# A change to a kernel

A Trainium2 kernel in raw Bass. Each change is traced through the code before it is run; then its result is given, and at the end why.

## The inputs

From the reference program:

~~~python
D_MODEL = 1024
BATCH = 1
SEQ = 256
DEPTH = 2
CTX_LEN = 256
GRID_W = 64
HEAD_DIM = 64
D_MIX = D_MODEL
SSD_WIDTH = 3 * D_MIX // 8
SSD_HEADS = SSD_WIDTH // HEAD_DIM
SSD_GROUPS = 2
SSD_STATE = 64
SSD_CHUNK = 128
HYENA_WIDTH = D_MIX // 4
HYENA_ORDER = 2
HYENA_BANDS = 16
HYENA_POS_DIM = 1 + 2 * HYENA_BANDS
HYENA_FILTER_HIDDEN = 64
MLSTM_WIDTH = D_MIX - SSD_WIDTH - HYENA_WIDTH
MLSTM_HEADS = MLSTM_WIDTH // HEAD_DIM
MLSTM_CHUNK = 128
SHORT_CONV = 3
N_GROUPS = 4
EXPERTS_PER_GROUP = 8
N_EXPERTS = N_GROUPS * EXPERTS_PER_GROUP
TOP_K_IN_GROUP = 2
EXPERT_HIDDEN = 256
N_MOD = 6
EPS = 1e-6
SSD_CONV_CH = SSD_WIDTH + 2 * SSD_GROUPS * SSD_STATE
IN_SIZES = (SSD_WIDTH, SSD_CONV_CH, 2 * SSD_HEADS, (HYENA_ORDER + 1) * HYENA_WIDTH,
            2 * MLSTM_WIDTH, MLSTM_WIDTH, MLSTM_WIDTH, 4 * MLSTM_HEADS)
IN_COLS = sum(IN_SIZES)
kernel_name = 'hybrid_ssd_hyena_mlstm_hmoe_dit'
~~~

The reference program's inputs, by name, type and shape:

~~~text
x: float32 [1, 256, 1024]
c: float32 [1, 1024]
ctx: float32 [1, 256, 1024]
c_ctx: float32 [1024]
w_mod: float32 [2, 1024, 6144]
b_mod: float32 [2, 6144]
norm1_w: float32 [2, 1024]
norm2_w: float32 [2, 1024]
w_in: float32 [2, 1024, 3364]
w_out: float32 [2, 1024, 1024]
ssd_conv_w: float32 [2, 3, 640]
ssd_conv_b: float32 [2, 640]
ssd_dt_bias: float32 [2, 2, 6]
ssd_a_log: float32 [2, 2, 6]
ssd_d: float32 [2, 6]
ssd_norm_w: float32 [2, 384]
hy_conv_w: float32 [2, 3, 768]
hy_conv_b: float32 [2, 768]
hy_pos_w1: float32 [2, 33, 64]
hy_pos_b1: float32 [2, 64]
hy_pos_w2: float32 [2, 64, 64]
hy_pos_b2: float32 [2, 64]
hy_pos_w3: float32 [2, 64, 1024]
hy_freq: float32 [2, 64]
hy_decay: float32 [2, 2, 2, 256]
hy_skip: float32 [2, 2, 256]
ml_conv_w: float32 [2, 3, 768]
ml_conv_b: float32 [2, 768]
ml_gate_b: float32 [2, 2, 2, 6]
ml_norm_w: float32 [2, 384]
grp_router_w: float32 [2, 1024, 4]
grp_router_b: float32 [2, 4]
exp_router_w: float32 [2, 1024, 32]
exp_router_b: float32 [2, 32]
moe_w_gate: float32 [2, 4, 8, 1024, 256]
moe_w_up: float32 [2, 4, 8, 1024, 256]
moe_w_down: float32 [2, 4, 8, 256, 1024]
final_norm_w: float32 [1024]
~~~

## The kernel

This version passes the check below. Parts that the changes do not touch are left out, as marked.

~~~python
from contextlib import ExitStack
import itertools
import concourse.bass as bass
from concourse import mybir
import numpy as np
F32 = mybir.dt.float32
U32 = mybir.dt.uint32
I32 = mybir.dt.int32
BF16 = mybir.dt.bfloat16
ALU = mybir.AluOpType
ACT = mybir.ActivationFunctionType
AX = mybir.AxisListType
P = 128
# ... lines 14 to 17 left out
NT = 4
# ... lines 19 to 28 left out
EXPERTS = N_GROUPS * PER_GROUP
# ... lines 30 to 47 left out
ITEM_ROWS = 64
MORE_ITEMS = (MOST_PAIRS - EXPERTS) // ITEM_ROWS
MOST_BLOCKS = -(-NT * P // ITEM_ROWS)
ITEMS = EXPERTS + MORE_ITEMS
# ... lines 52 to 112 left out
    def due(self, name):
        assert self.first or name in self.at, name
        sem, value = self.at.get(name, ("dve_done", 1000))
        return self.sems[sem], value
def build(nc, A, out, at, first):
    tally = Tally(at, first)
    tick, due = tally.tick, tally.due
    with ExitStack() as ctx:
# ... lines 121 to 125 left out
        pe_done, act_done, dve_done = sem("pe_done"), sem("act_done"), sem("dve_done")
# ... lines 127 to 186 left out
        qkT = sb("qkT", 6 * 512)
# ... lines 188 to 260 left out
        tri, iota = hfilt[:, 0:P], hfilt[:, P:2 * P]
        items, pair_no = hfilt[:, 2 * P:2 * P + ITEMS], hfilt[:, 2 * P + ITEMS:2 * P + ITEMS + 2 * NT + 1]
        slot_hot = hyT[:, 0:2 * NT * P].rearrange("p (n s) -> p n s", n=2 * NT)
        item_hot = qkT[:, 0:2 * NT * 2 * ITEMS].rearrange("p (n v i) -> p n v i", n=2 * NT, v=2)
        weight_of = ysum[:, 1216:1264]
# ... lines 266 to 268 left out
        rowsT_v = qkT[:, 0:2 * KB * ITEM_ROWS].rearrange("p (u k n) -> p u k n", u=2, k=KB)
        hid_v = ktok[:, 1024:1024 + 2 * EH].rearrange("p (u n) -> p u n", u=2)
        hidT_v = ysum[:, 768:768 + 4 * ITEM_ROWS].rearrange("p (u f n) -> p u f n", u=2, f=2)
# ... lines 272 to 326 left out
        def gate_parameters(eng, l):
# ... lines 328 to 331 left out
            for d in range(2):
                for copy in range(3):
                    s0, m0 = 32 * d + 8 * copy, 64 + 32 * d + 8 * copy
# ... lines 335 to 364 left out
        def _(sp):
            def weight(name, src, k):
# ... lines 367 to 375 left out
            def modulation(l, n):
                wm = A["w_mod"][l].rearrange("(p k) n -> p k n", k=KB)
                weight(("mod", l, n), wm[:, :, 256 * n:256 * n + 256], KB)
# ... lines 379 to 390 left out
            def inproj_weights(l):
                win = A["w_in"][l].rearrange("(p k) n -> p k n", k=KB)
                early = mods_of_inproj(l)
                for name, c0, n in (("hy", COL_HY, 768), ("qk", COL_QK, 768), ("xbc", COL_XBC, 640),
                                    ("v", COL_V, 384), ("z", COL_Z, 384), ("o", COL_O, 384)):
                    for q in range((n + 255) // 256):
                        w = min(256, n - 256 * q)
                        weight((name, l, q), win[:, :, c0 + 256 * q:c0 + 256 * q + w], KB)
# ... lines 399 to 403 left out
            for l in range(DEPTH):
                t0 = 0 if l == 0 else 2
# ... lines 406 to 449 left out
                for q in range(4):
                    weight(("wout", l, q), wo[:, :, 256 * q:256 * q + 256], KB)
                sp.wait_ge(*due(("hy z", l, 2)))
                for name, dst in (("tri", tri), ("iota", iota), ("items", items), ("pair_no", pair_no)):
# ... lines 454 to 483 left out
                for n in range(len(first), matrices):
                    sp.wait_ge(*due(("used", ("expert", l, behind[n]))))
                    if n == len(first):
                        sp.wait_ge(*due(("more table", l)))
# ... lines 488 to 493 left out
                if l + 1 == DEPTH:
                    sp.wait_ge(*due(("more table", l)))
# ... lines 496 to 538 left out
        def _(pe):
            def product(name, bank=None):
                if bank is None:
                    bank = turn[0] % BANKS
                    turn[0] += 1
                old = occupant.get(bank)
                if old:
                    pe.wait_ge(*due(("read", old)))
                occupant[bank] = name
                at[("bank", name)] = bank
                return banks[bank]
            def made(name, *also):
                return tick("pe_done", ("made", name), *also)
            def mm(o, a, b, s=True, e=True, **k):
                return nc.tensor.matmul(o, a, b, start=s, stop=e, **k)
            def busy(b, n):
                for _ in range(n):
                    mm(b[:, 256:512].rearrange("p (a n) -> p a n", a=2), ident[:, :],
                       ident[:, :].unsqueeze(1).broadcast_to([P, 2, P]))
# ... lines 558 to 563 left out
            def modulation(l, n, bank=None):
# ... lines 565 to 567 left out
                for k in range(KB):
                    g = k % 4
                    last = mm(b[32 * g:32 * g + 32, 0:256], condp_v[:, k, :], w[:, k, :], k < 4, k >= 4)
# ... lines 571 to 578 left out
            def filter_step(l, n, parts=range(4)):
                if n == 0:
                    b = product(("hid1", l))
                    pe.wait_ge(*due((f"hidden{l}_in",)))
                    mm(b[0:FH, 0:L], w1[0:POS, :], feats[0:POS, :]).then_inc(pe_done, made(("hid1", l)))
                elif n == 1:
                    b = product(("hid2", l))
                    if l == 0:
                        busy(b, 7)
                    pe.wait_ge(*due(("sin", l, 0)))
                    mm(b[0:FH, 0:L], w2[0:FH, :], hid_c[0:FH, :]).then_inc(pe_done, made(("hid2", l)))
                elif n == 2:
                    pe.wait_ge(*due((f"taps{l}_in",)))
                    for t in range(2):
                        for e in range(2):
                            b = product(("taps", l, t, e))
                            if (l, t, e) == (0, 0, 0):
                                busy(b, 8)
                            pe.wait_ge(*due(("sin", l, 1)))
                            mm(b[:, :], hid_c[0:FH, t::2], w3[0:FH, 512 * e:512 * e + 512]).then_inc(pe_done, made(("taps", l, t, e)))
                elif n == 3:
                    b = product(("tap rows", l))
                    pe.wait_ge(*due(("tabs", l)))
                    for g in range(4):
                        last = mm(b[32 * g:32 * g + 32, :], ones[:, 0:32], tabs_v[g // 2][:, g % 2, :, :])
                    last.then_inc(pe_done, made(("tap rows", l)))
                elif n == 4:
                    b = product(("tapsum", l))
                    pe.wait_ge(*due(("tap rows in", l)))
                    for i in range(4):
                        last = mm(b[:, i:i + 1], ysum[:, P * i:P * i + P], four[:, 0:1])
                    last.then_inc(pe_done, made(("tapsum", l)))
                else:
                    if l == 0:
                        pe.wait_ge(*due(("dft_in",)))
                    for m in parts:
# ... lines 615 to 618 left out
                        mm(b[:, :], dft_v[:, q, r, :], rhs).then_inc(pe_done, made(("spec", l, m)))
            for l in range(DEPTH):
                t0 = 0 if l == 0 else 2
                n0 = t0 * P
# ... lines 623 to 649 left out
                else:
                    small_columns()
                    blocks = [product(("h1", l, b, 1)) for b in range(4)]
                    busy(blocks[0], 6)
# ... lines 654 to 669 left out
                def gate_sums():
# ... lines 671 to 673 left out
                    for k in range(KB):
                        g = k % 2
                        last = mm(b[64 * g:64 * g + 64, :], wgr_v[:, k, :], hT_v[:, k, :], k < 2, k >= KB - 2)
                    last.then_inc(pe_done, made(("gate sums", l)))
                def gates():
                    for y in range(2):
                        b = product(("gates", l, y))
                        pe.wait_ge(*due(("gate sums in", l)))
                        mm(b[:, :], gsel_v[:, y, :], t2).then_inc(pe_done, made(("gates", l, y)))
                def channel_major(name, blocks, q, lo):
                    pe.wait_ge(*due(("load", (name, l, q))))
                    w = slot((name, l, q), KB)
                    for i in range(min(2, blocks - 2 * q)):
# ... lines 687 to 689 left out
                        for k in range(KB):
# ... lines 691 to 693 left out
                            last = mm(b[:, a0:512], w[:, k, i * P:(i + 1) * P], hT_v[:, k, a0:512],
# ... lines 695 to 702 left out
                def token_major(name, tiles, bank=None):
                    pe.wait_ge(*due(("load", (name, l, 0))))
                    pe.wait_ge(*due(("load", (name, l, 1))))
                    for t in tiles:
                        b = product((name, l, t), bank)
                        for q, (c0, c1) in enumerate(((0, 256), (256, 384))):
                            w = slot((name, l, q), KB)
                            for k in range(KB):
                                last = mm(b[:, c0:c1], hT_v[:, k, t * P:(t + 1) * P], w[:, k, 0:c1 - c0],
# ... lines 712 to 724 left out
                def hyena_spectra(o):
                    for q in range(2):
                        for r in (1, 0):
                            b = product(("zf", l, o, q, r))
                            pe.wait_ge(*due(("zt", l, o)))
                            mm(b[:, n0:512], dft_v[:, q, r, :], zt_v[:, r, n0:512]).then_inc(pe_done, made(("zf", l, o, q, r)))
                def hyena_back(o):
                    if l == 0:
                        pe.wait_ge(*due(("consts_in",)))
                    for c in range(2):
                        b = product(("yt", l, o, c))
                        pe.wait_ge(*due(("yf", l, o)))
                        for s in streams:
                            for r in range(2):
                                for q in range(2):
                                    last = mm(b[:, s * L + r * P:s * L + (r + 1) * P],
# ... lines 741 to 762 left out
                def decay_columns():
                    b = product(("dcb", l))
                    pe.wait_ge(*due(("diag", l)))
                    mm(b[:, :], ones[:, :], MX).then_inc(pe_done, made(("dcb", l)))
                units = [(i, d, i if d == 0 else BACK[i]) for i in range(NT) for d in range(2)]
                def weights_of(u):
                    i, d, c = units[u]
                    if c < t0:
                        return
                    ck = slice(c * P, (c + 1) * P)
                    def segment_rows(n, bank):
                        b = product(("w", l, u, n), bank)
                        mm(b[:, :], ident16[:, :], mask_v[:, d:d + 1, :].broadcast_to([P, 4, P]), True, False)
                        for i4 in range(4):
                            m, h = (4 * n + i4) // 6, (4 * n + i4) % 6
                            last = mm(b[:, i4 * P:(i4 + 1) * P], trio_v[:, 2 * m + d, h:h + 1].broadcast_to([P, P]), RL16[:, ck],
# ... lines 779 to 783 left out
                    for q in range(4):
                        for j in range(2):
                            keys, queries = (qk_v[64 * j:64 * j + 64, 3 + q, ck], qk_v[64 * j:64 * j + 64, q, ck]) if q < 3 else \
                                (xbc_v[64 * j:64 * j + 64, 3, ck], xbc_v[64 * j:64 * j + 64, 4, ck])
                            last = mm(both[j][:, q * P:(q + 1) * P], keys, queries)
# ... lines 789 to 851 left out
                def outputs_of(u):
                    i, d, c = units[u]
                    ck = slice(c * P, (c + 1) * P)
                    if c >= t0:
# ... lines 856 to 858 left out
                        for h in range(HEADS):
                            last = mm(b[:, h * HD:(h + 1) * HD], sc_v[:, u % 2, h // 3, (h % 3) * P:(h % 3 + 1) * P],
                                      xdt[:, h * HD:(h + 1) * HD])
                        last.then_inc(pe_done, made(("ys", l, u)))
                        if i > 0:
                            both = [product(("carried", l, u, j), 5 + j) for j in range(2)]
                            pe.wait_ge(*due(("state", l, u - 2)))
                            for q in range(4):
                                for j in range(2):
                                    r_, n0_, n1_ = slice(64 * j, 64 * j + 64), (195, 260, 325, 0)[q], (260, 325, 390, 195)[q]
                                    last = mm(both[j][:, n0_:n1_], qk_v[r_, q, ck] if q < 3 else xbc_v[r_, 4, ck],
# ... lines 870 to 874 left out
                        for j in range(2):
                            for q in range(3):
                                n0_ = 195 * j + 65 * q
                                last = mm(b[:, n0_:n0_ + 65], sc_v[:, u % 2, 2 + j, q * P:(q + 1) * P], va_v[:, c, 2 * q + j, :])
                        last.then_inc(pe_done, made(("mn", l, u)))
                    if i < NT - 1:
# ... lines 881 to 883 left out
                        for g in range(2):
                            mm(b[64 * g:64 * g + 64, 0:195], xtok_v[:, c, 384 + 64 * g:384 + 64 * g + 64], xde[:, 195 * g:195 * g + 195])
                        for q in range(3):
                            for j in range(2):
                                h = 2 * q + j
                                last = mm(b[64 * j:64 * j + 64, 195 + 65 * q:260 + 65 * q], ktok_v[:, c, h * HD:(h + 1) * HD],
# ... lines 890 to 919 left out
                def gate_rows(n):
                    if n == 1:
                        for s in streams:
                            b = product(("grow", l, n, s))
                            pe.wait_ge(*due(("gate bias", l, n)))
                            for q in range(2):
                                last = mm(b[64 * q:64 * q + 64, :], gate_four[:, 1 - s:2 - s].broadcast_to([P, 64]),
# ... lines 927 to 929 left out
                    for s in streams:
                        for q in range(2):
                            b = product(("grow", l, n, s, q))
                            pe.wait_ge(*due(("gate bias", l, n)))
                            mm(b[:, :], gate_four[:, 1 - s:2 - s].broadcast_to([P, P]),
                               modrow(3 * n + 2)[:, 512 * q:512 * q + 512]).then_inc(pe_done, made(("grow", l, n, s, q)))
                order = MIX_ORDER[l]
                def out_quarter(t, half, q, b):
                    pe.wait_ge(*due(("load", ("wout", l, 2 * half + q))))
                    for tile in (t,) if l or t < 2 else order[2:]:
                        pe.wait_ge(*due(("read", ("ymt", l, tile))))
                    pe.wait_ge(*due(("hy z", l, 2)))
                    w = slot(("wout", l, 2 * half + q), KB)
                    for k in range(KB):
                        mixed_k = hy_v[:, k - 3, :] if k in (3, 4) else yT_v[:, k, :]
                        last = mm(b[:, 256 * q:256 * q + 256], mixed_k[:, t * P:(t + 1) * P], w[:, k, :],
# ... lines 946 to 949 left out
                def normed_columns(t):
                    for half in range(2):
                        b = product(("h2", l, t, half))
                        if t == order[-1] and half == 0:
                            busy(b, (6, 8)[l])
# ... lines 955 to 958 left out
                def router(t):
                    b = product(("router", l, t))
                    if t == order[-1]:
                        busy(b, 3)
                    pe.wait_ge(*due(("h2T", l, t, "act")))
                    pe.wait_ge(*due(("h2T", l, t, "dve")))
                    for k in range(KB):
                        last = mm(b[:, 0:36], hT_v[:, k, t * P:(t + 1) * P], rw_v[:, k, :], k == 0, k == KB - 1)
# ... lines 967 to 973 left out
                def rank_of(b, t):
                    mm(b[:, 32 * t:32 * t + 32], tri, chosen_v[:, t, :], t == t0, t == t0)
                    return mm(b[:, 32 * t + 32:160].rearrange("p (n e) -> p n e", e=32), ones[:, :],
                              chosen_v[:, t:t + 1, :].broadcast_to([P, NT - t, 32]), t == t0, t == NT - 1)
                if l:
                    turn[0] = 0
                    mixed(order[0])
                for n, t in enumerate(order):
                    b = product(("out", l, t, 0))
                    for q in range(2):
                        out_quarter(t, 0, q, b)
                    if n:
                        normed_columns(order[n - 1])
                    elif l == 0:
                        mixed(order[1])
                        gate_rows(0)
                    b = product(("out", l, t, 1))
                    out_quarter(t, 1, 0, b)
                    if n:
                        router(order[n - 1])
                    elif l:
                        mixed(order[1])
                    out_quarter(t, 1, 1, b)
                    if n == 0:
                        if l == 0:
                            mixed(order[2])
                            mixed(order[3])
                        else:
                            gate_rows(0)
                ranks = product(("rank", l))
                pe.wait_ge(*due((f"route{l}_in",)))
                if l == 0:
                    pe.wait_ge(*due(("chosen", l, 0)))
                    for t in range(2):
                        rank_of(ranks, t)
                normed_columns(order[-1])
                router(order[-1])
                pair_bank = product(("pair table", l))
                busy(pair_bank, (6, 9)[l])
                pe.wait_ge(*due(("chosen", l, 2)))
                for t in range(2, NT):
                    last = rank_of(ranks, t)
                last.then_inc(pe_done, made(("rank", l)))
                gate_rows(1)
                b = pair_bank
                busy(b, (5, 6)[l])
                for y in range(2):
                    pe.wait_ge(*due(("pair hot", l, y)))
                    for t in range(t0, NT):
# ... lines 1023 to 1040 stand in the diff
                        last = nc.tensor.transpose(b[:, k * R:(k + 1) * R], rows_v[r0:r0 + R, j % 2, k * P:(k + 1) * P],
                                                   ident[r0:r0 + R, r0:r0 + R])
                    last.then_inc(pe_done, made(("gathered", l, j)))
                def gate_up(j):
                    keys = [("expert", l, 3 * j + y) for y in range(2)]
                    b = product(("gate up", l, j))
                    if j == 0:
                        busy(b, 1)
                    pe.wait_ge(*due(("rowsT", l, j)))
                    for key in keys:
                        pe.wait_ge(*due(("load", key)))
                    for k in range(KB):
                        for y in range(2):
                            last = mm(b[R * y:R * y + R, 0:EH], rowsT_v[:, j % 2, k, :], columns_of(at[("slot", keys[y])], 256 * k, 256),
                                      k == 0, k == KB - 1)
                    last.then_inc(pe_done, made(("gate up", l, j), *[("used", key) for key in keys]))
                def hidden(j):
                    b = product(("hidden", l, j))
                    pe.wait_ge(*due(("hid", l, j)))
                    for f in range(2):
                        last = nc.tensor.transpose(b[:, f * R:(f + 1) * R], hid_v[0:R, j % 2, f::2],
                                                   ident[0:R, 0:R])
                    last.then_inc(pe_done, made(("hidden", l, j)))
                def down(j):
                    key = ("expert", l, 3 * j + 2)
                    b = product(("down", l, j))
                    pe.wait_ge(*due(("load", key)))
                    pe.wait_ge(*due(("hidT", l, j)))
                    s = at[("slot", key)]
                    for f in range(2):
                        for half in range(2):
                            last = mm(b[R * half:R * half + R, :], hidT_v[:, j % 2, f, :],
                                      columns_of(s, 1024 * f + 512 * half, 512), f == 0, f == 1)
                    last.then_inc(pe_done, made(("down", l, j), ("used", key)))
                def late(t):
                    b = [product(("late", l, t, half)) for half in range(2)]
                    pe.wait_ge(*due(("late hot", l)))
                    for n in range(LATE_ITEMS):
                        j = items_now - LATE_ITEMS + n
                        pe.wait_ge(*due(("result", l, j)))
                        for half in range(2):
                            rows = slice(R * half, R * half + R)
                            last = mm(b[half][:, :], late_hot[l][rows, n, t - 2, :], res_v[rows, j % 2, :],
# ... lines 1084 to 1089 stand in the diff
                        pe.wait_ge(*due(("more table", l)))
                        flag = pe.value_load(more_flag[0:1, :], min_val=0, max_val=MORE_ITEMS)
                    if l + 1 < DEPTH and j in FILTER_ITEMS[:5]:
                        filter_step(l + 1, FILTER_ITEMS.index(j))
                    if l + 1 < DEPTH and 0 <= j - FILTER_ITEMS[5] < 2:
                        filter_step(l + 1, 5, (2 * (j - FILTER_ITEMS[5]), 2 * (j - FILTER_ITEMS[5]) + 1))
                    if j + 1 < items_now:
                        gathered(j + 1)
                    if j:
                        down(j - 1)
                    hidden(j)
                down(items_now - 1)
                for t in (2, 3):
                    late(t)
                pe.drain().then_inc(pe_done, tick("pe_done", ("end", "pe", l, "moe")))
                with pe.If(flag != 0):
                    pe.wait_ge(*due(("end", "act", l, "moe")))
                    pe.wait_ge(*due(("end", "dve", l, "moe")))
                    pe.nop().then_inc(more_pe[l], 1)
                    with pe.Fori(0, MORE_ITEMS - EXTRA[l]) as i:
                        pe.wait_ge(more_rows_in[l], i * 16 + 16)
                        for k in range(KB):
                            last = nc.tensor.transpose(banks[k // 4][:, k % 4 * P:(k % 4 + 1) * P],
                                                       rows_v[:, 1, k * P:(k + 1) * P], ident[:, :])
                        last.then_inc(more_pe[l], 1)
                        pe.wait_ge(more_dve[l], i * MORE_DVE[l] + 2)
                        pe.wait_ge(more_weights[l], i * 48 + 48)
                        for k in range(KB):
                            for y in range(2):
                                last = mm(banks[2][R * y:R * y + R, 0:EH], rowsT_v[:, 0, k, :], slot_v(SLOTS + y, KB)[:, k, :],
                                          k == 0, k == KB - 1)
                        last.then_inc(more_pe[l], 1)
                        pe.wait_ge(more_dve[l], i * MORE_DVE[l] + 3)
                        for f in range(2):
                            last = nc.tensor.transpose(banks[3][:, f * P:(f + 1) * P], hid_v[:, 0, f::2],
                                                       ident[:, :])
                        last.then_inc(more_pe[l], 1)
                        pe.wait_ge(more_dve[l], i * MORE_DVE[l] + 4)
                        for f in range(2):
                            for half in range(2):
                                last = mm(banks[4][R * half:R * half + R, :], hidT_v[:, 0, f, :],
                                          slot_v(SLOTS + 2, 2)[:, f, 512 * half:512 * half + 512], f == 0, f == 1)
                        last.then_inc(more_pe[l], 1)
                    pe.wait_ge(more_dve[l], (MORE_ITEMS - EXTRA[l]) * MORE_DVE[l])
        def consumer(who, eng, sem_name):
            done = tally.sems[sem_name]
# ... lines 1136 to 1138 left out
            def bank(name):
                return banks[at[("bank", name)]]
# ... lines 1141 to 1147 left out
        def _(pool):
# ... lines 1149 to 1168 left out
            for l in range(DEPTH):
                t0 = 0 if l == 0 else 2
# ... lines 1171 to 1182 left out
                R, items_now = ITEM_ROWS, EXPERTS + EXTRA[l]
# ... lines 1184 to 1190 left out
                for j in range(items_now):
# ... lines 1192 to 1195 left out
                    if j == 0:
                        pool.wait_ge(*due(("pair table", l)))
                    if j == 5:
                        pool.wait_ge(*due(("more table", l)))
# ... lines 1200 to 1204 left out
                    if late == 0:
                        pool.wait_ge(*due(("late hot", l)))
# ... lines 1207 to 1228 left out
        def _(act):
# ... lines 1230 to 1264 left out
            for l in range(DEPTH):
                t0 = 0 if l == 0 else 2
                n0 = t0 * P
# ... lines 1268 to 1400 left out
                def segments(u):
                    i, d, c = units[u]
                    if c < t0:
                        return
                    if u >= 2 and units[u - 2][2] >= t0:
# ... lines 1406 to 1545 left out
                R = ITEM_ROWS
# ... lines 1547 to 1549 left out
                for j in range(items_now):
# ... lines 1551 to 1554 left out
                    if j == 5:
                        act.wait_ge(*due(("more table", l)))
# ... lines 1557 to 1577 left out
        def _(dve):
# ... lines 1579 to 1587 left out
            def copy(o, a, *names):
                step(V.tensor_copy(o, a), *names)
# ... lines 1590 to 1598 left out
            copy(ident16[:, :], ident[:, :])
# ... lines 1600 to 1608 left out
                    step(V.tensor_reduce(modc_v[:, l, m, 4 * half:4 * half + 4, :], parts, AX.X, ADD), ("read", name))
# ... lines 1610 to 1631 left out
            def filter_step(l, n, parts=range(2)):
                if n < 2:
                    two_pi = 2 * np.pi
                    c1 = 6.28125
                    c2 = float(np.float32(two_pi - c1))
                    c3 = float(np.float32(two_pi - c1 - c2))
# ... lines 1638 to 1658 left out
                elif n == 3:
                    dve.wait_ge(*due(("made", ("tap rows", l))))
                    copy(ysum[:, 0:512], bank(("tap rows", l))[:, :], ("read", ("tap rows", l)), ("tap rows in", l))
# ... lines 1662 to 1668 left out
                else:
                    for q in parts:
# ... lines 1671 to 1673 left out
                        copy(high, bank(odd)[:, :], ("read", odd))
                        tt(low, bank(even)[:, :], high, ADD)
                        tt(high, *((high, bank(even)[:, :]) if q else (bank(even)[:, :], high)), SUB, ("read", even))
            for l in range(DEPTH):
                t0 = 0 if l == 0 else 2
                n0 = t0 * P
                streams = range(0 if l == 0 else 1, 2)
                def modulators(n):
                    stt(ab_v[:, 2 * n, :, :], modc_v[:, l, 3 * n + 1, :, :], 1.0,
                        nw_v[:, n, :].unsqueeze(2).broadcast_to([P, KB, 2]), ADD, MUL)
                    copy(ab_v[:, 2 * n + 1, :, :], modc_v[:, l, 3 * n, :, :], ("ab", l, n))
                def small_columns():
                    dve.wait_ge(*due(("made", ("pcol", l))))
                    b = bank(("pcol", l))
                    copy(pcol[:, 0:78], b[:, 0:78], ("read", ("pcol", l)))
# ... lines 1689 to 1798 left out
                for blk in range(6):
# ... lines 1800 to 1804 left out
                    conv("hy", blk, hy_v, 20, 38, 6, t0 // 2, *([("hy z", l, 0)] if blk == 1 else []))
# ... lines 1806 to 1811 left out
                if l == 0:
                    dve.wait_ge(*due(("consts_in",)))
                    copy(mask16[:, :], ysum[:, 1024:1024 + 2 * P])
                dve.wait_ge(*due(("made", ("gate sums", l))))
                copy(t2, bank(("gate sums", l))[:, :], ("read", ("gate sums", l)), ("gate sums in", l))
                conv("qk", 0, qk_v, 44, 62, 6, t0 // 2)
# ... lines 1818 to 1827 left out
                conv("qk", 1, qk_v, 44, 62, 6, t0 // 2)
# ... lines 1829 to 1839 left out
                def cumulative_rows():
# ... lines 1841 to 1844 left out
                    copy(RL[s_, :], CUM[s_, :])
                    ts(RS[s_, :], CUM[s_, :], -1.0, None, MUL, None)
                    copy(ND[s_, :], SP[s_, :])
                    tt(RS[m_, :], RS[m_, :], CUM[m_, :], SUB)
                def running_maxima():
                    step(V.memset(t2[m_, :], 0.0))
                    copy(t2[64:96, P::P], CUM[64:96, P - 1:511:P])
                    for a, z in ((127, 128), (511, 0), (383, 384)):
                        copy(t2[96:128, a:a + 1], CUM[96:128, z:z + 1])
# ... lines 1854 to 1858 left out
                def scan_exponents():
# ... lines 1860 to 1864 left out
                    copy(U[s_, :], CUM[s_, :])
                    for c in range(NT):
                        ts(U[m_, c * P:(c + 1) * P], RL[m_, c * P:(c + 1) * P], mc[m_, c:c + 1], None, ADD, None)
                    for m in range(2):
                        copy(small[64 * m:64 * m + 32, 8:12], RL[64 * m:64 * m + 32, P - 1::P])
                        copy(small[64 * m + 32:64 * m + 64, 8:12], RL[64 * m + 32:64 * m + 64, 0::P])
                    tt(MX[m_, :], MX[m_, :], CUM[m_, :], ADD, ("g4", l))
                filtered(0)
                for blk in range(2, 4):
                    conv("qk", blk, qk_v, 44, 62, 6, t0 // 2 if blk < 3 else 0)
# ... lines 1875 to 1887 left out
                for blk in range(2, 5):
                    conv("xbc", blk, xbc_v, 0, 15, 5, t0 // 2 if blk == 4 else 0)
# ... lines 1890 to 1896 left out
                copy(RL16, RL)
                stt(RL, RL16, tcol[:, 4:5], RL, MUL, ADD)
                copy(RL16, RL)
# ... lines 1900 to 1902 left out
                for m in range(2):
                    copy(last_ex[64 * m:64 * m + 32, :], EX[64 * m:64 * m + 32, P - 1::P])
                    copy(last_ex[64 * m + 32:64 * m + 64, :], EX[64 * m + 32:64 * m + 64, 0::P])
# ... lines 1906 to 1910 left out
                def scores(u, m):
                    i, d, c = units[u]
                    if c < t0:
# ... lines 1914 to 1926 left out
                def prep(u):
                    i, d, c = units[u]
                    if u:
# ... lines 1930 to 1932 left out
                        elif pc >= t0:
# ... lines 1934 to 1944 left out
                def ssd_sums(u):
                    i, d, c = units[u]
                    if c >= t0:
# ... lines 1948 to 1955 left out
                def carried_sums(u):
                    i, d, c = units[u]
                    if c >= t0:
# ... lines 1959 to 1969 left out
                def ml_sums(u):
                    i, d, c = units[u]
                    if c >= t0:
# ... lines 1973 to 1977 left out
                        else:
                            copy(sums, own, ("read", ("mn", l, u)))
# ... lines 1980 to 1992 left out
                def next_state(u):
                    i, d, c = units[u]
                    if i < NT - 1:
                        dve.wait_ge(*due(("made", ("st", l, u))))
                        b, s = bank(("st", l, u))[:, 0:390], state_v[:, d, :]
                        if i == 0:
                            copy(s, b, ("read", ("st", l, u)), ("state", l, u))
# ... lines 2000 to 2151 left out
                nt = NT - t0
                taken = [0]
                def room(n):
                    taken[0] += n
                    return ktok[:, taken[0] - n:taken[0]]
                dve.wait_ge(*due((f"route{l}_in",)))
                rank, blk, item = (room(nt * 32).rearrange("p (t n) -> p t n", t=nt) for _ in range(3))
                both = room(2 * nt * 32).rearrange("p (y t n) -> p y t n", y=2, t=nt)
                more, upto, first_of, base = room(32), room(32), room(32), room(32)
                slot_of, item_of, experts_of = room(2 * NT), room(2 * NT), room(MORE_ITEMS)
                slot_v2, item_v2 = (a.rearrange("p (y t) -> p y t", y=2) for a in (slot_of, item_of))
                step(V.memset(experts_of, 0.0))
                ts(base, items[:, 0:32], -1.0, EXPERTS - 1.0, MUL, ADD)
                dve.wait_ge(*due(("made", ("rank", l))))
                b = bank(("rank", l))
                ranks, count = b[:, 32 * t0:P].rearrange("p (t n) -> p t n", n=32), b[:, P:P + 32]
                ts(blk, ranks, 0.5 - ITEM_ROWS / 2, BLOCK_MAGIC, ADD, ADD)
                ts(blk, blk, BLOCK_MAGIC, None, SUB, None)
                tt(rank, ranks, blk, SUB)
                ts(more, count, -0.5 - ITEM_ROWS / 2, BLOCK_MAGIC, ADD, ADD, ("read", ("rank", l)))
                ts(more, more, BLOCK_MAGIC, 0.0, SUB, MAX)
                step(V.tensor_tensor_scan(upto, ones[:, 0:32], more, 0.0, MUL, ADD))
                tt(first_of, upto, more, SUB)
                stt(base, first_of, 1.0 / ITEM_ROWS, base, MUL, ADD)
                stt(item, blk, 1.0 / ITEM_ROWS, base.unsqueeze(1).broadcast_to([P, nt, 32]), MUL, ADD)
                stt(item, blk, 0.5, item, ALU.is_gt, MUL)
                tt(item, item, items[:, 0:32].unsqueeze(1).broadcast_to([P, nt, 32]), ADD)
                for val, to in ((rank, slot_v2), (item, item_v2)):
                    tt(both, val.unsqueeze(1).broadcast_to([P, 2, nt, 32]), masks[:, :, t0:, :], MUL)
                    step(V.tensor_reduce(to[:, :, t0:], both, AX.X, ADD))
                def wide(a, n, width):
                    return a[:, n].unsqueeze(2).broadcast_to([P, nt, width])
                def hot(y):
                    return slice(y * NT + t0, y * NT + NT)
                for y in range(2):
                    tt(slot_hot[:, hot(y), :], iota.unsqueeze(1).broadcast_to([P, nt, P]), wide(slot_of, hot(y), P), ALU.is_equal)
                    tt(item_hot[:, hot(y), 0, :], items.unsqueeze(1).broadcast_to([P, nt, ITEMS]), wide(item_of, hot(y), ITEMS),
                       ALU.is_equal)
                    tt(item_hot[:, hot(y), 1, :], item_hot[:, hot(y), 0, :], wide(pair_no, hot(y), ITEMS), MUL, ("pair hot", l, y))
                dve.wait_ge(*due(("made", ("pair table", l))))
                pair, later = room(ITEMS), room(ITEMS)
                ts(pair, bank(("pair table", l))[:, 0:ITEMS], NOWHERE, None, ADD, None, ("read", ("pair table", l)))
                ts(later, pair, NT * P - 0.5, -1.0 * NT * P, ALU.is_gt, MUL)
                tt(token_of[:, 0:ITEMS], later, pair, ADD, ("item tables", l))
                ts(pair, pair, 2.0, None, MUL, None)
                tt(pair_of[:, 0:ITEMS], pair, pair_no[:, 2 * NT:2 * NT + 1].broadcast_to([P, ITEMS]), ADD, ("pair table", l))
                dve.wait_ge(*due(("r4", l)))
                step(V.tensor_reduce(gsum[:, t0:], ge_v[:, t0:], AX.X, ADD))
                stt(den[:, t0:], e2[:, t0:], 1.0, gsum[:, t0:], ADD, MUL)
                step(V.reciprocal(den[:, t0:], den[:, t0:]))
# ... lines 2202 to 2209 stand in the diff
                numbers = items[:, 0:MORE_ITEMS].unsqueeze(2).broadcast_to([P, MORE_ITEMS, 32])
                def over(a):
                    return a.unsqueeze(1).broadcast_to([P, MORE_ITEMS, 32])
                for a in (first_of, upto):
                    ts(a, a, 1.0 / ITEM_ROWS, None, MUL, None)
                tt(each, numbers, over(first_of), ALU.is_ge)
                def more_table():
                    tt(also, numbers, over(upto), ALU.is_lt)
                    tt(each, each, also, MUL)
                    tt(each, each, over(items[:, 0:32]), MUL)
                    step(V.tensor_reduce(experts_of, each, AX.X, ADD))
                    copy(more_expert, experts_of)
                    ts(upto[:, 31:32], upto[:, 31:32], -1.0 * EXTRA[l], 0.0, ADD, MAX)
                    copy(more_flag, upto[:, 31:32], ("more table", l))
                R2, items_now = ITEM_ROWS, EXPERTS + EXTRA[l]
                def rows_columns(j):
                    if j >= 2:
                        dve.wait_ge(*due(("made", ("gate up", l, j - 2))))
                    name = ("gathered", l, j)
                    dve.wait_ge(*due(("made", name)))
                    copy(rowsT_v[:, j % 2, :, :], bank(name)[:, :].rearrange("p (k n) -> p k n", k=KB),
                         ("read", name), ("rowsT", l, j))
                def gated_halves(j):
                    if j >= 2:
                        dve.wait_ge(*due(("scattered", l, j - 2)))
                    name = ("down", l, j)
                    dve.wait_ge(*due(("made", name)))
                    if l and j == 0:
                        dve.wait_ge(*due(("grow in", l, 1, 1)))
                    stt(res_v[:, j % 2, :], bank(name)[:, :], weight_of[:, j:j + 1], gate_halves[1] if l else row_gate[:, j % 2, :],
                        MUL, MUL, ("read", name), ("result", l, j))
                def row_gates(j):
                    if j == 0:
                        for s in range(2):
                            dve.wait_ge(*due(("grow in", l, 1, s)))
                    ts(row_gate[:, j % 2, :], gate_halves[0], context_of[:, j:j + 1], None, MUL, None)
                    stt(row_gate[:, j % 2, :], gate_halves[1], latent_of[:, j:j + 1], row_gate[:, j % 2, :], MUL, ADD)
                def late_rows():
                    late = slice(items_now - LATE_ITEMS, items_now)
                    copy(late_token, token_of[:, late])
                    tt(late_step, late_token.unsqueeze(2).broadcast_to([P, 2, 8]),
                       steps[:, 64:72].unsqueeze(1).broadcast_to([P, 2, 8]), SUB)
                    if l == 0:
                        stt(late_pair, latent_of[:, late], 2.0 * NOWHERE, pair_of[:, late], MUL, ADD)
                    for n in range(LATE_ITEMS):
                        tt(late_hot[l][:, n, :, :].rearrange("p t (h c) -> p (t h) c", c=64),
# ... lines 2256 to 2261 stand in the diff
                more_table()
                for j in range(items_now):
                    name = ("gate up", l, j)
                    dve.wait_ge(*due(("made", name)))
                    dve.wait_ge(*due(("sg", l, j)))
                    tt(hid_v[0:R2, j % 2, :], hid_v[0:R2, j % 2, :], bank(name)[R2:2 * R2, 0:EH], MUL,
                       ("read", name), ("hid", l, j))
                    if j + 1 < items_now:
                        rows_columns(j + 1)
                    if l == 0:
                        row_gates(j)
                    if j:
                        gated_halves(j - 1)
                    if j == 5:
                        flag = dve.value_load(more_flag[0:1, :], min_val=0, max_val=MORE_ITEMS)
                    if j >= 2:
                        dve.wait_ge(*due(("made", ("down", l, j - 2))))
                    name = ("hidden", l, j)
                    dve.wait_ge(*due(("made", name)))
                    copy(hidT_v[:, j % 2, :, :], bank(name)[:, 0:2 * R2].rearrange("p (f n) -> p f n", f=2),
                         ("read", name), ("hidT", l, j))
                    if l + 1 < DEPTH and j in FILTER_ITEMS[:5]:
                        filter_step(l + 1, FILTER_ITEMS.index(j))
                    if l + 1 < DEPTH and 0 <= j - FILTER_ITEMS[5] < 2:
                        filter_step(l + 1, 5, (j - FILTER_ITEMS[5],))
                    if j == items_now - 6:
                        late_rows()
                pair_sum(l, 2)
                gated_halves(items_now - 1)
                pair_add(l, 2)
                pair_late(l, 2)
                pair_sum(l, 3)
                pair_add(l, 3)
                pair_late(l, 3)
                dve.drain().then_inc(dve_done, tick("dve_done", ("end", "dve", l, "moe")))
                with dve.If(flag != 0):
                    dve.wait_ge(*due(("end", "pe", l, "moe")))
                    dve.wait_ge(*due(("end", "act", l, "moe")))
                    with dve.Fori(0, MORE_ITEMS - EXTRA[l]) as i:
                        dve.wait_ge(more_pe[l], i * MORE_PRODUCTS + 2)
                        for half in range(2):
                            V.tensor_copy(rowsT_v[:, 0, 4 * half:4 * half + 4, :], banks[half][:, :].rearrange(
                                "p (k n) -> p k n", k=4)[:, :, 0:R2]).then_inc(more_dve[l], 1)
                        dve.wait_ge(more_act[l], i + 1)
                        V.tensor_tensor(hid_v[0:R2, 0, :], hid_v[0:R2, 0, :], banks[2][R2:2 * R2, 0:EH], MUL).then_inc(more_dve[l], 1)
                        dve.wait_ge(more_pe[l], i * MORE_PRODUCTS + 4)
# ... lines 2308 to 2311 left out
                        V.tensor_scalar(res_more, banks[4][:, :], weight_of[:, bass.ds(more, 1)], None, MUL).then_inc(more_dve[l], 1)
# ... lines 2313 to 2315 left out
                            V.scalar_tensor_tensor(gate, gate_halves[1], latent_of[:, bass.ds(more, 1)], gate, MUL, ADD).then_inc(more_dve[l], 1)
                        dve.wait_ge(more_dve[l], i * MORE_DVE[l] + done)
                        V.tensor_tensor(res_more, res_more, gate, MUL).then_inc(more_dve[l], 1)
                    count = (MORE_ITEMS - EXTRA[l]) * MORE_DVE[l]
                    dve.wait_ge(more_dve[l], count)
                    dve.wait_ge(more_pairs[l], 32)
                    for n, (y, t) in enumerate(itertools.product(range(2), (2, 3))):
                        V.tensor_tensor(x_v[:, t, :], x_v[:, t, :], two_v[l][t][:, y, :], ADD).then_inc(more_dve[l], 1)
                        dve.wait_ge(more_dve[l], count + n + 1)
                    dve.drain().then_inc(more_sums[l], 1)
            def normed_output(t):
                dve.wait_ge(*due(("rstd", DEPTH, 1, t)))
                stt(xn_v[:, t - 2, :], x_v[:, t, :], small[:, 4 + t:5 + t], final_w, MUL, MUL, ("result", t - 2))
            inverse(DEPTH, 2, 1)
            dve.wait_ge(*due(("norm_in",)))
            normed_output(2)
            inverse(DEPTH, 3, 1)
            normed_output(3)
def constants():
    f4 = np.float32
    p, t = np.arange(P), np.arange(L)
    s_gt_l = p[:, None] > p[None, :]
    mask = np.stack([np.where(s_gt_l, NEG, 0.0), np.where(s_gt_l.T, NEG, 0.0)], 1)
    keep = np.ones((P, 4, P), f4)
    keep[(p // 32) % 2 == 0, :, 0] = 0.0
    keep[(p // 32) % 2 == 1, :, P - 1] = 0.0
    ang = 2 * np.pi * (((2 * p[:, None] + 1) * t[None, :]) % (4 * L)) / (4 * L)
    cos, sin = np.cos(ang), -np.sin(ang)
    inv = np.stack([np.stack([m[:, 0::2], m[:, 1::2]], 1) for m in (cos, sin)], 1)
    dft = inv.transpose(3, 1, 2, 0)
    tf = t.astype(f4)
    tu = tf / f4(L - 1)
    bands = np.linspace(1e-4, 15, 16).astype(f4)
    fa = (f4(2 * np.pi / L) * tf[:, None] * bands[None, :]).astype(f4)
    feats = np.concatenate([tu[:, None], np.cos(fa), -np.sin(fa)], -1).T
    tcol = np.zeros((P, 6), f4)
    tcol[:, 0], tcol[:, 1] = -tu[0::2], -tu[1::2]
    tcol[:, 2] = p != 0
    tcol[:, 3] = np.where(p < 64, 1.0, -1.0)
    tcol[:, 4] = np.where(p % 32 >= 8, -1.0, 0.0)
    tcol[:, 5] = np.where(p % 32 >= 16, -1.0, 0.0)
    gsel = np.zeros((P, 2, P), f4)
    for d in range(2):
        for h in range(HEADS):
            for j0, copy in itertools.product((0, 64), (0, 8, 16)):
                gsel[j0 + 6 * d + h, 0, 32 * d + h + copy] = 1.0
                row = 64 + 32 * d + HEAD_ORDER.index(h) + copy
# ... lines 2363 to 2369 stand in the diff
    c = {k: np.ascontiguousarray(a.reshape(a.shape[0], -1).astype(f4)) for k, a in c.items()}
    return c
_INS = ['x', 'c', 'ctx', 'c_ctx', 'w_mod', 'b_mod', 'norm1_w', 'norm2_w', 'w_in', 'w_out', 'ssd_conv_w',
        'ssd_conv_b', 'ssd_dt_bias', 'ssd_a_log', 'ssd_d', 'ssd_norm_w', 'hy_conv_w', 'hy_conv_b', 'hy_pos_w1',
        'hy_pos_b1', 'hy_pos_w2', 'hy_pos_b2', 'hy_pos_w3', 'hy_freq', 'hy_decay', 'hy_skip', 'ml_conv_w',
        'ml_conv_b', 'ml_gate_b', 'ml_norm_w', 'grp_router_w', 'grp_router_b', 'exp_router_w', 'exp_router_b',
        'moe_w_gate', 'moe_w_up', 'moe_w_down', 'final_norm_w']
def kernel(**inputs):
    import concourse.bacc as _bacc
    from concourse.bass_utils import run_bass_kernel_spmd as _run
    arrays = {n: np.ascontiguousarray(inputs[n]) for n in _INS}
    arrays.update({"const_" + k: a for k, a in constants().items()})
    arrays["ml_gate_b"] = np.ascontiguousarray(arrays["ml_gate_b"][..., list(HEAD_ORDER)])
    at = {}
    for first in (True, False):
        nc = _bacc.Bacc("TRN2", target_bir_lowering=False, num_devices=1)
        args = {n: nc.dram_tensor(f"in_{n}", a.shape, mybir.dt.from_np(a.dtype), kind="ExternalInput").ap()
                for n, a in arrays.items()}
        res = nc.dram_tensor("out_0", (1, L, D), F32, kind="ExternalOutput").ap()
        build(nc, args, res, at, first)
    r = _run(nc, [{f"in_{n}": a for n, a in arrays.items()}], core_ids=[0])
    return r.results[0]["out_0"]
~~~

## The check

Each version is built for the chip and then run in the instruction-level simulator with its race detector on. The run must end, and the outputs must be finite and agree with the reference within bounds. A version can fail by a data race, a semaphore race, a deadlock, NaN or inf, wrong values, a read of memory that it has not written, or a refusal by the build. The simulator fills memory that was never written with NaN and refuses most reads of bytes that still belong to an earlier tile.

## Change 1, to the kernel above

~~~diff
--- before.py
+++ after.py
@@ -1023,18 +1023,12 @@
                         last = mm(b[:, 0:ITEMS], slot_hot[:, y * NT + t, :], item_hot[:, y * NT + t, 1, :],
                                   (y, t) == (0, t0), (y, t) == (1, NT - 1))
                 last.then_inc(pe_done, made(("pair table", l)))
-                b = product(("weight table", l))
-                pe.wait_ge(*due(("weight hot", l)))
-                combos = [y * NT + t for y in range(2) for t in range(t0, NT)]
-                for n in combos:
-                    last = mm(b[:, 0:ITEMS], slot_hot[:, n, :], item_hot[:, n, 0, :], n == combos[0], n == combos[-1])
-                last.then_inc(pe_done, made(("weight table", l)))
                 stage_end(l, "router")
                 R, items_now = ITEM_ROWS, EXPERTS + EXTRA[l]
                 def gathered(j):
                     b = product(("gathered", l, j))
                     if j == 0:
-                        busy(b, (2, 4)[l])
+                        busy(b, (6, 5)[l])
                     pe.wait_ge(*due(("rows", l, j)))
                     r0 = j % 4 // 2 * R
                     for k in range(KB):
@@ -1084,6 +1078,12 @@
                                       n == 0, n == LATE_ITEMS - 1)
                     last.then_inc(pe_done, made(("late", l, t)))
                 gathered(0)
+                b = product(("weight table", l))
+                pe.wait_ge(*due(("weight hot", l)))
+                combos = [y * NT + t for y in range(2) for t in range(t0, NT)]
+                for n in combos:
+                    last = mm(b[:, 0:ITEMS], slot_hot[:, n, :], item_hot[:, n, 0, :], n == combos[0], n == combos[-1])
+                last.then_inc(pe_done, made(("weight table", l)))
                 for j in range(items_now):
                     gate_up(j)
                     if j == 5:
@@ -2202,8 +2202,6 @@
                 tt(m2[:, t0:], den[:, t0:], e2[:, t0:], MUL)
                 for y, share in enumerate((den, m2)):
                     tt(item_hot[:, hot(y), 0, :], item_hot[:, hot(y), 0, :], wide(share, slice(t0, NT), ITEMS), MUL, ("weight hot", l))
-                dve.wait_ge(*due(("made", ("weight table", l))))
-                copy(weight_of[:, 0:ITEMS], bank(("weight table", l))[:, 0:ITEMS], ("read", ("weight table", l)))
                 stage_end(l, "router")
                 each = ysum[:, 0:MORE_ITEMS * 32].rearrange("p (j e) -> p j e", j=MORE_ITEMS)
                 also = ysum[:, 480:480 + MORE_ITEMS * 32].rearrange("p (j e) -> p j e", j=MORE_ITEMS)
@@ -2256,6 +2254,8 @@
                            steps[:, 0:64].unsqueeze(1).broadcast_to([P, 4, 64]),
                            late_step[:, n, 4:8].unsqueeze(2).broadcast_to([P, 4, 64]), ALU.is_equal, ("late hot", l))
                 rows_columns(0)
+                dve.wait_ge(*due(("made", ("weight table", l))))
+                copy(weight_of[:, 0:ITEMS], bank(("weight table", l))[:, 0:ITEMS], ("read", ("weight table", l)))
                 if l == 0:
                     ts(latent_of, token_of[:, 0:48], 2.0 * P - 0.5, None, ALU.is_gt, None)
                     ts(context_of, latent_of, -1.0, 1.0, MUL, ADD)
@@ -2363,7 +2363,7 @@
                 gsel[j0 + 12 + 12 * d + h, 1, row] = 1.0
                 gsel[j0 + 18 + 12 * d + h, 0, row] = 1.0
     c = dict(ident=np.eye(P), gsel=gsel, mask=mask, keep=keep, dft=dft, inv=inv / L, feats=feats, tcol=tcol,
-             tri=p[:, None] < p[None, :], iota=np.tile(p % 4 * (ITEM_ROWS // 4) + p % ITEM_ROWS // 4, (P, 1)),
+             tri=p[:, None] < p[None, :], iota=np.tile(p % 16 + 16 * ((p // 16 % 4) ^ (p % 4)), (P, 1)),
              steps=np.tile(np.concatenate([np.arange(64), 64 * np.arange(8)]), (P, 1)), zeros=np.zeros((2 * P, D)), items=np.tile(np.arange(ITEMS), (P, 1)),
              pair_no=np.concatenate([p[:, None] - NOWHERE + P * np.arange(2 * NT)[None, :], p[:, None] // ITEM_ROWS], 1),
              iom=np.tile(np.arange(EXPERTS) - 99.0, (P, 1)))
~~~

### Trace

1. Hunks in order.
 - PE: the `("weight table", l)` block leaves the spot before `stage_end(l, "router")`. The warm-up in `gathered(0)` grows from `busy(b, (2, 4)[l])` to `(6, 5)[l]`, writing columns 256:512 of the gathered bank.
 - PE: the block returns directly after `gathered(0)`. It reads `slot_hot` (hyT) and `item_hot` (qkT) and takes one rotating bank.
 - DVE: the wait on made `("weight table", l)` and the copy to `weight_of` leave the spot before `stage_end`.
 - DVE: they return directly after `rows_columns(0)`, which writes `rowsT_v` (qkT).
 - Constants: `iota` becomes another map of 128 columns to ranks.

2. Do the extra `busy` products spoil the gathered bank? They are matmuls into `b[:, 256:512]` with start and stop set. The eight transposes then write `b[:, k * R:(k + 1) * R]`, k = 0..7, R = 64, so all 512 columns are rewritten on the same engine. The Trainium skill's PSUM page says matmul writes land in issue order. `product` has already waited for the bank's old reader. This closes as a change of timing only.

3. Does the new bank order deadlock? PE order is pair table, gathered 0, weight table, gate up 0. DVE waits for made gathered 0, copies with `("read", name)`, then waits for made weight table. PE needs nothing from DVE between the two except `("weight hot", l)`, which DVE ticks before `stage_end`. Gather 0 needs `("rows", l, 0)`, and the printed pool wait for j = 0 is on `("pair table", l)`, ticked before the weight work. `product` waits only for the read of the bank's previous occupant. No cycle appears in the printed lines.

4. Is the new `iota` a permutation in each half? The value is low + 16 * (h ^ (low % 4)), with low = p % 16 and h = p // 16 % 4. For low = 0, h = 0..3 gives 0, 16, 32, 48. For low = 1 it gives 17, 1, 49, 33. For low = 15 it gives 63, 47, 31, 15. XOR by a fixed number permutes 0..3, so p = 0..63 covers 0..63 once, and p = 64..127 repeats the same values. The pair and weight tables use the same `slot_hot`, so a token and its weight stay on one row. This closes.

5. Is `weight_of` written before its first use? The copy now precedes `more_table()` and the item loop. The first printed DVE use is `gated_halves(0)`, called at j = 1. The columns are ysum 1216:1264, while `each` uses columns from 0 and `also` from 480, each MORE_ITEMS * 32 wide. `hidT_v` covers 768:1024. With MORE_ITEMS at most 15 (`each` and `also` are 480 apart), neither reaches 1216. This closes for these accesses.

6. Are the operands of the moved matmuls still intact and protected? Two of the aliases are:
 - `item_hot = qkT[:, 0:2 * NT * 2 * ITEMS]`, laid out (n, v, i).
 - `rowsT_v = qkT[:, 0:2 * KB * ITEM_ROWS]`; with KB = 8 (D_MODEL 1024 over 128) its u = 0 half is qkT columns 0:512.
 ITEMS is more than 32, since ITEMS = EXPERTS + MORE_ITEMS. Hence `item_hot[:, 0, 0, :]` starts at column 0. In layer 1 the first combo is n = 2, starting at 4 * ITEMS; with ITEMS at most 48 that is at most column 192. Both starts are inside 0:512.

7. What orders the write against those reads? DVE `rows_columns(0)` executes `dve.wait_ge(*due(("made", name)))` with name `("gathered", l, 0)`, then copies all of `rowsT_v[:, 0, :, :]`. That increment comes from the last transpose of `gathered(0)`. PE then issues the weight matmuls, eight in layer 0 and four in layer 1. Their increment is awaited by DVE only after the copy, by the moved `dve.wait_ge(*due(("made", ("weight table", l))))`.

8. Can another wait close it? `("weight hot", l)` orders DVE's earlier `item_hot` writes before PE's reads, not the reads before the later overwrite. `product(("weight table", l))` waits for an old bank reader, not for qkT. `stage_end` now precedes the matmuls on PE and the copy on DVE, so it cannot cover reads issued later. Before the change, DVE passed made weight table before `rows_columns(0)`, and that was the guard. The skill's overview says engines run in parallel and synchronise only through semaphores. DVE may thus overwrite columns 0:512 while PE reads them: an unordered write after read, and equally a read of row data in place of one-hot shares.

9. Finding: the moved wait has exposed the overlap of `item_hot` and `rowsT_v[:, 0]` in both layers. Wrong expert weights could follow, but the missing order exists on every schedule and is met first in layer 0. The `iota`, warm-up and bank-order changes closed. The forecast is a data race on SBUF between PE's weight-table matmuls and DVE's first rows copy.

Verdict before the run: it fails with a data race (chance of passing: 4 in 100).

### Result

The version failed with a data race.

~~~text
RaceCondition: Single-core race (core 0)
WRITE(qkT) without proper synchronization with prior op READ(qkT) which is PE instruction #1492, but this WRITE is only synchronized with PE instructions through #1491.
Prior Instruction I-2880 :  PE Matmult wait:S[dve_done]>=552 out=[dt.float32@bank7_set:[[512, 128], [1, 47]]] in=[dt.float32@qkT_set:[[3072, 128], [1, 47]], dt.float32@hyT_set:[[3072, 128], [1, 128]]] start_tensor_calc=True stop_tensor_calc=False tile_size=(128, 128) tile_position=(0, 0) 
Current Instruction I-10727 : DVE TensorCopy wait:S[pe_done]>=254 out=[dt.float32@qkT_set:[[3072, 128], [1, 512]]] in=[dt.float32@bank6_set:[[512, 128], [1, 512]]]  update:S[dve_done]++1
~~~

## Trying a fix

Steps 6 to 8 found it: PE #1492 (I-2880, 47 columns of qkT) is the first `weight table` matmul; DVE I-10727 (512 columns) is the copy in `rows_columns(0)`. Its pe_done>=254 covers `gathered` only, through #1491. The moved wait must precede that copy.

~~~diff
--- before.py
+++ after.py
@@ -2254,6 +2254,6 @@
                            steps[:, 0:64].unsqueeze(1).broadcast_to([P, 4, 64]),
                            late_step[:, n, 4:8].unsqueeze(2).broadcast_to([P, 4, 64]), ALU.is_equal, ("late hot", l))
+                dve.wait_ge(*due(("made", ("weight table", l))))
                 rows_columns(0)
-                dve.wait_ge(*due(("made", ("weight table", l))))
                 copy(weight_of[:, 0:ITEMS], bank(("weight table", l))[:, 0:ITEMS], ("read", ("weight table", l)))
                 if l == 0:
~~~

DVE now passes the last weight matmul before it overwrites qkT, in both layers; PE keeps `gathered(0)` first and the `weight_of` copy stays late. No cycle appears: the matmuls need `weight hot`, ticked earlier, and a bank whose old reader does not follow this wait. The remaining risk is a left-out line that relied on `stage_end` to cover the weight matmuls, or a second race hidden by the first; both look unlikely. Chance of passing: 88 in 100.

The patched version passed the check.

The pass confirms the moved wait: in both layers DVE's first rows copy now follows the weight matmuls. It was not run on a chip. The patch cures the fault and keeps the PE order, the late `weight_of` copy, the warm-up and `iota`; it gives up the overlap of that rows copy with those matmuls. "covers `gathered` only" is too narrow: the count covers all PE work through #1491. The forecast's bank reader rested partly on left-out lines.

## Why change 1 failed

The deciding rule, that engines run in parallel and are ordered only by semaphores, comes from the Trainium skill's overview; the check applies it. More than one order protected these lines before the change: among them, DVE waited for the weight product before its rows copy, and the gathered count itself followed the weight matmuls on PE. A chip can be harmed too, since row data can replace one-hot shares while PE reads them. No chip run shows it.

The trace in hindsight. The forecast was right, and steps 6 and 7 decided it. Step 8 called the DVE wait on the weight product "the guard", but in the original the gathered count also followed the weight matmuls on PE, so more than one order was lost; the patched version restores the DVE wait alone, and that suffices. The message settles the bound on ITEMS in step 6: it is 47, so layer 1 starts at column 188, under the stated 192. The count of eight and four combos in step 7 holds. Step 8 touches `stage_end`, whose body is left out, but its place before the matmuls suffices for the argument. The "Hence" in step 6 does not follow from the size of `ITEMS`: `item_hot[:, 0, 0, :]` starts at column 0 whatever `ITEMS` is.

To carry over. When a product is moved past another whose increment releases a copy on a second engine, check whether that copy's destination aliases the moved product's operands, and whether any wait before that copy still covers the moved product.
